# A change to a kernel

A Trainium2 kernel in raw Bass. Each change is traced through the code before it is run; then its result is given, and at the end why.

## The inputs

From the reference program:

~~~python
D_MODEL = 1024
BATCH = 1
SEQ = 512
DEPTH = 1
D_MIX = D_MODEL
GLA_WIDTH = D_MIX // 2
GLA_HEADS = 4
GLA_DV = GLA_WIDTH // GLA_HEADS
GLA_DK = GLA_DV // 2
GLA_KW = GLA_HEADS * GLA_DK
GLA_GATE_RANK = 16
GLA_TAU = 16.0
GLA_CHUNK = 64
ATT_WIDTH = D_MIX - GLA_WIDTH
ATT_HEADS = 8
ATT_HD = ATT_WIDTH // ATT_HEADS
ROT_DIM = ATT_HD // 4
ROPE_THETA = 500000.0
DILATED_PATTERNS = ((128, 1), (512, 4), (2048, 16))
ATT_BLOCK = 128
D_FF = 2816
EPS = 1e-6
IN_SIZES = (GLA_KW, GLA_KW, GLA_WIDTH, GLA_WIDTH, GLA_GATE_RANK, ATT_WIDTH, ATT_WIDTH, ATT_WIDTH)
D_IN = GLA_KW * 2 + GLA_WIDTH * 2 + GLA_GATE_RANK + ATT_WIDTH * 3
kernel_name = "hymba_gla_dilated_macaron_layer"
_drawn_inputs = setup_inputs
def setup_inputs(seed: int = 0) -> dict:
    key = jax.random.key(seed)
    ks = jax.random.split(key, 20)
    f32 = jnp.float32
    def nrm(k, shape, fan_in):
        return jax.random.normal(k, shape, f32) * (fan_in ** -0.5)
    def gain(k, shape):
        return 1.0 + 0.02 * jax.random.normal(k, shape, f32)
    x = jax.random.normal(ks[0], (BATCH, SEQ, D_MODEL), f32)
    positions = jnp.broadcast_to(jnp.arange(SEQ, dtype=jnp.int32)[None, :], (BATCH, SEQ))
    return {
        "x": x,
        "positions": positions,
        "ffn1_norm": gain(ks[1], (DEPTH, D_MODEL)),
        "ffn1_w1": nrm(ks[2], (DEPTH, D_MODEL, D_FF), D_MODEL),
        "ffn1_w3": nrm(ks[3], (DEPTH, D_MODEL, D_FF), D_MODEL),
        "ffn1_w2": nrm(ks[4], (DEPTH, D_FF, D_MODEL), D_FF),
        "mix_norm": gain(ks[5], (DEPTH, D_MODEL)),
        "w_in": nrm(ks[6], (DEPTH, D_MODEL, D_IN), D_MODEL),
        "gla_w_a2": nrm(ks[7], (DEPTH, GLA_GATE_RANK, GLA_KW), GLA_GATE_RANK),
        "gla_b_a": 0.01 * jax.random.normal(ks[8], (DEPTH, GLA_KW), f32),
        "gla_out_norm": gain(ks[9], (DEPTH, GLA_WIDTH)),
        "att_out_norm": gain(ks[10], (DEPTH, ATT_WIDTH)),
        "w_out": nrm(ks[11], (DEPTH, D_MIX, D_MODEL), D_MIX),
        "ffn2_norm": gain(ks[12], (DEPTH, D_MODEL)),
        "ffn2_w1": nrm(ks[13], (DEPTH, D_MODEL, D_FF), D_MODEL),
        "ffn2_w3": nrm(ks[14], (DEPTH, D_MODEL, D_FF), D_MODEL),
        "ffn2_w2": nrm(ks[15], (DEPTH, D_FF, D_MODEL), D_FF),
        "final_norm": gain(ks[16], (D_MODEL,)),
    }
def setup_inputs(seed=0):
    import zlib
    import numpy as np
    out = dict(_drawn_inputs(seed))
    spreads = {}
    factors = {'ffn1_norm': 4.655,
     'gla_b_a': 25.91,
     'gla_out_norm': 156.916,
     'att_out_norm': 87.273,
     'ffn2_norm': 25.359,
     'final_norm': 23.348}
    for name, (base, spread) in spreads.items():
        noise = np.random.default_rng([zlib.crc32(name.encode()), seed]).standard_normal(out[name].shape)
        drawn = base * np.exp(spread * noise) if base else spread * noise
        out[name] = __import__('jax').numpy.asarray(drawn.astype(out[name].dtype))
    for name, factor in factors.items():
        out[name] = (out[name] * factor).astype(out[name].dtype)
    return out
~~~

## The kernel

This version passes the check below. Parts that the changes do not touch are left out, as marked.

~~~python
import math
from contextlib import ExitStack
import numpy as np
import concourse.bass as bass
from concourse import mybir
F32 = mybir.dt.float32
F32R = mybir.dt.float32r
I32 = mybir.dt.int32
U32 = mybir.dt.uint32
ALU = mybir.AluOpType
ACT = mybir.ActivationFunctionType
P = 128
D = 1024
S = 512
KC = D // P
ST = S // P
D_FF = 2816
FT = D_FF // P
PARTS = ((0, 12), (12, 22))
GLA_W, GLA_H, GLA_DV, GLA_DK, GLA_KW, GLA_RANK, CHUNK = 512, 4, 128, 64, 256, 16, 64
ATT_W, ATT_H, HD, ROT = 512, 8, 64, 16
# ... lines 22 to 26 left out
T_GQ, T_GK, T_GR, T_AQ, T_AK, T_GA = 0, 2, 4, 8, 9, 16
UP_W, A_W, V_W = 2 * D, 2 * D, 4 * S
FFN_UNITS = FT + 2 * KC
FFN_TILES = 2 * FT + 2 * KC
MIX_UNITS = 4 + 2 + 2 + 4 + 4
GA_COLS = 32
MIX_TILES = 1 + 16 + 8 + 8
# ... lines 34 to 40 stand in the diff
PAIRS = KC // 2
QUAD = 4 * P
B22_AT, B21_AT, B11_AT, B12_AT = 0, QUAD, 2 * QUAD, 3 * QUAD
UP_AT = {(0, 0): B11_AT, (0, 1): B12_AT, (1, 0): B21_AT, (1, 1): B22_AT}
G_FFN1, G_MIX, G_FFN2, G_FINAL, G_GLA, G_ATT, G_BA = 0, 8, 16, 24, 32, 36, 40
N_GAINS = 42
# ... lines 47 to 53 left out
HALF = S // 2
# ... lines 55 to 59 left out
GLA_BANKS = (0, 1, 4, 5)
ATT_BANKS = (6, 2, 3, 7)
# ... lines 62 to 68 left out
def layer_program(nc, xw_dram, positions, gains_in, up1, down1, w_proj, w_ga, w_v, w_a2, w_o, up2, down2,
                  const_in, masks_in, final_gain, out):
    ctx = ExitStack()
    with ctx:
        def sb(name, shape, dt=F32, scope=ctx):
            return scope.enter_context(nc.sbuf_tensor(name, shape, dt))
        def sem(name):
            return ctx.enter_context(nc.semaphore(name))
        def ffn_hidden(n):
            scope = ExitStack()
            g_hi = sb(f"g_hi{n}", [P, PARTS[0][1], S], F32R, scope)
            g_lo = sb(f"g_lo{n}", [P, PARTS[0][1], S], F32R, scope)
            scope.close()
            return g_hi, g_lo
# ... lines 83 to 89 left out
        v_gla = sb("v_gla", [P, ST, GLA_W], F32, mix_low)
# ... lines 91 to 106 left out
        h_hi, h_lo = h_both[:, 0, :, :], h_both[:, 1, :, :]
        w_hi = [sb(f"w_hi{j}", [P, UP_W], F32R) for j in range(2)]
        w_lo = [sb(f"w_lo{j}", [P, UP_W], F32R) for j in range(2)]
# ... lines 110 to 119 left out
        rstd_tok = sb("rstd_tok", [P, ST])
        nrm = sb("nrm", [P, 3, ST])
# ... lines 122 to 124 left out
        rope_c = sb("rope_c", [P, S])
        rope_s = sb("rope_s", [P, S])
        ones_r = sb("ones_r", [P, P], F32R)
        ang, turn, part = rope_c, snap_gate[0], snap_gate[1]
        ident = const[:, C_ID:C_ID + P]
        ones = const[:, C_ONE:C_ONE + P]
        def ffn_memory(n):
            scope = ExitStack()
            gate = sb(f"gate{n}", [P, S], F32, scope)
            prod = sb(f"prod{n}", [P, S], F32, scope)
            above = ExitStack()
            sums = sb(f"tok_sums{n}", [P, PAIRS, 2, 4, S // 2], F32R, above)
# ... lines 137 to 143 stand in the diff
            return (*hidden_mem[n], gate, prod), token if n == 2 else None
        tok_sums = {}
        ffn_mem = {1: ffn_memory(1)[0]}
        mix = ExitStack()
        gt.append([gt1_0, sb("gt1_1", [P, S], F32, mix)])
# ... lines 149 to 159 left out
        k_tok = sb("k_tok", [P, 2 * ST, P], F32, late)
        k_blocks = sb("k_blocks", [P, 2 * ST, P], F32, late)
# ... lines 162 to 176 left out
        ffn_mem[2], (x_tok, tok_sq, tok_ms, x_blocks) = ffn_memory(2)
        spare_chunk = PARTS[0][1] - 1
        att_sum_halves = h_hi[:, 5, :], h_lo[:, 5, :]
        sum_halves = [(hidden_mem[n][0][:, spare_chunk, :], hidden_mem[n][1][:, spare_chunk, :]) for n in (1, 1, 2)]
        ps = [ctx.enter_context(nc.psum_tensor(f"bank{b}", [P, S], F32)) for b in range(8)]
# ... lines 182 to 184 left out
        warm_zero = sem("warm_zero")
        pos_landed = sem("pos_landed")
        w_in = [sem(f"w_in{j}") for j in range(2)]
        first_round = sem("first_round")
        first_split = sem("first_split")
# ... lines 190 to 204 left out
        w_round = sem("w_round")
        w_split = sem("w_split")
# ... lines 207 to 219 left out
        tile_done = sem("tile_done")
# ... lines 221 to 223 left out
        h_round = sem("h_round")
        h_ready = sem("h_ready")
# ... lines 226 to 285 left out
        gla_spread_done = sem("gla_spread_done")
        og_rows = sem("og_rows")
        gla_half = sem("gla_half")
        unit_done = sem("unit_done")
        gain_landed = sem("gain_landed")
        x_turned = sem("x_turned")
# ... lines 292 to 297 stand in the diff
        tok_root = sem("tok_root")
        tok_rstd = sem("tok_rstd")
        fin_last = sem("fin_last")
        ag_done = sem("ag_done")
        ag_out = sem("ag_out")
        u_done = sem("u_done")
# ... lines 304 to 309 left out
        def first_cols(k):
            return slice(2 * k * P, 2 * (k + 1) * P)
        U_MIX, U_FFN2 = FFN_UNITS, FFN_UNITS + MIX_UNITS
        T_MIX, T_FFN2 = FFN_TILES, FFN_TILES + MIX_TILES
        U_LAST = 2 * FFN_UNITS + MIX_UNITS - KC
        N_UNITS = U_LAST + LAST_UNITS
        T_LAST = 2 * FFN_TILES + MIX_TILES - KC
# ... lines 317 to 321 left out
        def slot_of(u):
            return first_half[u] % 2
# ... lines 324 to 333 left out
        def last_bank(t, half):
            return ps[(4 + 2 * t + half) % 8]
# ... lines 336 to 347 left out
        def head_tiles(p):
            return (o_hi[:, p, :], o_lo[:, p, :]) if p < 2 else (h_hi[:, 4 + p, :], h_lo[:, 4 + p, :])
# ... lines 350 to 355 left out
        def strips(s):
            out, at = [], 0
            for i in ATT_TILES[s % PER_PAIR]:
                out.append((i, slice(at, at + P * (i + 1))))
# ... lines 360 to 462 left out
        def _(act):
# ... lines 464 to 668 left out
            U, T = U_MIX - 1, T_MIX
# ... lines 670 to 742 left out
            def scale_scalar(s):
                act.wait_ge(rden_done, s + 1)
                for e in range(2):
                    if on_scalar(s, e):
                        for i, cols in strips(s):
                            q = stat(s, i, e)
                            strip = probs[s % PROB_BUFS][e][:, cols]
                            ins = nc.scalar.activation(strip, strip, ACT.Copy, scale=rden[:, q:q + 1])
                        ins.then_inc(act_scaled, 1)
# ... lines 752 to 762 left out
            def high_heads(p):
                act.wait_ge(pv_done, PER_PAIR * (p + 1))
                nc.scalar.activation(sq_att[p], ps[6 + p % 2][:], ACT.Square).then_inc(att_squared, 1)
                nc.scalar.activation(head_tiles(p)[0], ps[6 + p % 2][:], ACT.Copy,
                                     scale=gains[:, G_ATT + p, :]).then_inc(att_round, 1)
# ... lines 768 to 796 left out
            nc.scalar.activation(rstd[:], ps[7][:], ACT.Ln, bias=const[:, C_EPS:C_EPS + 1],
                                 scale=1.0 / ATT_W).then_inc(att_ln, 1)
            act.wait_ge(att_ln, 1)
            nc.scalar.activation(rstd[:], rstd[:], ACT.Exp, scale=-0.5).then_inc(att_rstd, 1)
            UO, TO = U + 13, T + 25
# ... lines 802 to 818 left out
            nc.scalar.activation(credit[:], credit[:], ACT.Sqrt)
            for v in range(2, LAST_UNITS):
                for move in MOVES_BEFORE[v]:
                    move_blocks(move)
                act.wait_ge(unit_done, v - 1)
# ... lines 824 to 840 stand in the diff
                cols = slice(q * HALF, q * HALF + HALF)
                nc.scalar.activation(x_tok[:, ST - 1, cols], ffn_mem[2][3][:, cols], ACT.Copy,
                                     scale=nrm[:, 1, ST - 1:ST]).then_inc(fin_last, 1)
            act.wait_ge(fin_last, 2)
            act.dma_start(out[ST - 1][:, HALF:S], x_tok[:, ST - 1, HALF:S]).then_inc(stored, 16)
            act.wait_ge(fin_done, 2 * ST)
            act.dma_start(out[ST - 1][:, S + HALF:D], x_tok[:, ST - 1, S + HALF:D]).then_inc(stored, 16)
        @block.vector
        def _(dve):
            def split(u, i, size):
                dve.wait_ge(w_round, first_half[u] + 1 + 2 * i)
                nc.vector.tensor_tensor(w_lo[slot_of(u)][:, 0:size], raw[u % 2][:, 0:size],
                                        w_hi[slot_of(u)][:, 0:size].bitcast(F32), ALU.subtract).then_inc(w_split, 1)
            def quads(cols):
                return cols.rearrange("p (a f) -> p a f", f=2 * P)
            def add_blocks(u):
# ... lines 857 to 859 left out
                if s:
                    dve.wait_ge(w_split, first_half[sevens[s - 1]] + 2)
                a22, a21 = quads(r[:, B22_AT:B22_AT + QUAD]), quads(r[:, B21_AT:B21_AT + QUAD])
                a11, a12 = quads(r[:, B11_AT:B11_AT + QUAD]), quads(r[:, B12_AT:B12_AT + QUAD])
                nc.vector.tensor_tensor(spare(0, 2), a22, a21, ALU.add).then_inc(w_sums, 1)
                nc.vector.tensor_tensor(spare(4, 6), a11, a21, ALU.add).then_inc(w_sums, 1)
                dve.wait_ge(w_sums, 4 * s + 2)
                nc.vector.tensor_tensor(spare(2, 4), spare(0, 2), a11, ALU.add).then_inc(w_sums, 1)
                dve.wait_ge(w_sums, 4 * s + 3)
                nc.vector.tensor_tensor(spare(6, 8), spare(2, 4), a12, ALU.add).then_inc(w_sums, 1)
            def low_half(m):
# ... lines 871 to 874 left out
                s, hi, lo = sevens.index(u), w_hi[m % 2], w_lo[m % 2]
                if side == 0:
# ... lines 877 to 879 left out
                    dve.wait_ge(w_round, m + 1)
                else:
                    dve.wait_ge(w_round, m + 1)
# ... lines 883 to 885 left out
                nc.vector.tensor_tensor(quads(lo[:, at:at + 2 * QUAD]), spare(4 * side, 4 * side + 4),
                                        quads(hi[:, at:at + 2 * QUAD]).bitcast(F32), ALU.subtract).then_inc(w_split, 1)
# ... lines 888 to 899 left out
            def low_h(count, m, col):
                dve.wait_ge(h_round, count + 1)
                nc.vector.scalar_tensor_tensor(h_lo[:, m, :], x[:, m, 0:S], gains[:, col + m, :],
                                               h_hi[:, m, :].bitcast(F32), ALU.mult, ALU.subtract).then_inc(h_ready, 1)
            def clear_sums():
                nc.vector.memset(sumsq[:], 0.0).then_inc(sq_added, 1)
            def add_square(layer, m):
                dve.wait_ge(sq_done, 8 * (layer - 1) + m + 1)
                dve.wait_ge(sq_added, 9 * (layer - 1) + m + 1)
                nc.vector.tensor_tensor(sumsq[:], sumsq[:], square[:], ALU.add).then_inc(sq_added, 1)
# ... lines 910 to 913 left out
            def root_of_tokens(n, factor):
                dve.wait_ge(rstd_done, n + 1)
                for t in range(ST):
                    tok = slice(t * P, (t + 1) * P)
                    ins = nc.vector.tensor_tensor_reduce(out=sumsq[:, tok], in0=rstd[:, tok], in1=ident, scale=factor,
                                                         scalar=0.0, op0=ALU.mult, op1=ALU.add,
                                                         accum_out=rstd_tok[:, t:t + 1])
                ins.then_inc(tok_diag, 1)
# ... lines 922 to 947 left out
            def ffn(layer, base, tbase, g_hi, g_lo, gate, prod, next_gain):
                gb = FT * (layer // 2)
                for kind, u0, t0, n, a in ffn_phases(base, tbase):
# ... lines 951 to 1029 left out
                    def down(i, j):
                        m = 2 * i + j
                        dve.wait_ge(tile_done, t0 + m + 1)
# ... lines 1033 to 1035 left out
                        nc.vector.scalar_tensor_tensor(x[:, m, 0:S], prod[:], 0.5, x[:, m, 0:S],
                                                       ALU.mult, ALU.add).then_inc(tile_out, 1)
# ... lines 1038 to 1045 left out
                    if kind == "up":
                        if a == 0:
                            if layer:
                                low_squares(NORM[layer])
                                mean_square(NORM[layer], ps[6][:], D, rstd[:])
# ... lines 1051 to 1060 left out
                    for j in range(2):
                        if j and layer == 0 and a:
                            dve.wait_ge(ga_in, 16)
                            nc.vector.tensor_tensor(w_gate[:], raw_ga[:],
                                                    gains[:, G_MIX:G_MIX + KC, :].broadcast_to([P, KC, GA_COLS]),
                                                    ALU.mult).then_inc(ga_scaled, 1)
                            dve.wait_ge(wa2_round, 1)
                            nc.vector.tensor_tensor(wa2_lo[:], wa2[:], wa2_hi[:].bitcast(F32),
# ... lines 1069 to 1075 stand in the diff
                else:
                    dve.wait_ge(w_round, 1)
                nc.vector.tensor_tensor(w_lo[0][:, first_cols(m)], x[:, m, S:S + 2 * P],
                                        w_hi[0][:, first_cols(m)].bitcast(F32),
                                        ALU.subtract).then_inc(first_split if m < KC - 1 else w_split, 1)
                low_h(m, m, G_FFN1)
            split(1, 0, unit_size(1))
            for m in range(1, KC):
# ... lines 1084 to 1086 left out
                nc.vector.tensor_tensor(sumsq[:], sumsq[:], first_squares[m], ALU.add).then_inc(first_sum, 1)
# ... lines 1088 to 1091 left out
            def chain(ins):
                steps[0] += 1
                ins.then_inc(dve_step, 1)
                dve.wait_ge(dve_step, steps[0])
            mean_square(1, ps[6][:], D, rstd[:])
# ... lines 1097 to 1100 left out
            U, T = U_MIX - 1, T_MIX
            def query_tile(w, t):
                dve.wait_ge(tile_done, t + 1)
# ... lines 1104 to 1108 left out
            def project(unit, tile, t):
                for w in range(2):
                    dve.wait_ge(tile_done, t + w + 1)
                    nc.vector.tensor_tensor(projT[:, tile + w, :], ps[2 * ((unit + 1) % 2) + w][:], rstd[:],
                                            ALU.mult).then_inc(tile_out, 1)
            def values_out(values, banks, t0):
                dve.wait_ge(tok_diag, 1)
                for t in range(ST):
                    dve.wait_ge(tile_done, t0 + t + 1)
                    nc.vector.tensor_scalar(values[:, t, :], ps[banks[t]][:], rstd_tok[:, t:t + 1], None,
                                            ALU.mult).then_inc(tile_out, 1)
            def rotate(n):
# ... lines 1121 to 1126 left out
                half = ROT // 2
                shuffled = (square, sumsq)[n % 2]
                nc.vector.stream_shuffle(shuffled[:], projT[:, t, :],
                                         [(c + half) % ROT if c < ROT else c for c in range(32)]).then_inc(rope_shuf, 1)
                dve.wait_ge(rope_shuf, n + 1)
                nc.vector.tensor_tensor(shuffled[:], shuffled[:], rope_s[:], ALU.mult).then_inc(rope_sin, 1)
            def rotated(n):
# ... lines 1134 to 1136 left out
                nc.vector.tensor_tensor(projT[:, t, :], projT[:, t, :], (square, sumsq)[n % 2][:],
                                        ALU.add).then_inc(rope_done, 1)
            def mask_scores(s):
                for e in range(2):
# ... lines 1141 to 1143 left out
                    for i, cols in strips(s):
                        q = stat(s, i, e)
                        ins = nc.vector.tensor_tensor_reduce(
# ... lines 1147 to 1149 left out
                    ins.then_inc(s_masked, 1)
            def split_quarter(u, q):
                cols = slice(q * S, q * S + S)
                if q < 3:
                    dve.wait_ge(quarter_round, q + 1)
                else:
                    dve.wait_ge(w_round, first_half[u] + 1)
                ins = nc.vector.tensor_tensor(w_lo[slot_of(u)][:, cols], raw[u % 2][:, cols],
# ... lines 1158 to 1160 left out
            def scale_probs(s):
# ... lines 1162 to 1166 left out
                for e in range(2):
                    if not on_scalar(s, e):
                        for i, cols in strips(s):
                            q = stat(s, i, e)
                            strip = probs[s % PROB_BUFS][e][:, cols]
                            ins = nc.vector.tensor_scalar(strip, strip, rden[:, q:q + 1], None, ALU.mult)
# ... lines 1173 to 1178 left out
            def add_heads(p):
# ... lines 1180 to 1182 left out
                nc.vector.tensor_tensor(sq_att[0], sq_att[0], sq_att[p], ALU.add).then_inc(att_summed, 1)
# ... lines 1184 to 1187 left out
            def gla_cumsum(p):
                dve.wait_ge(log_done, p + 1)
                chain(nc.vector.scalar_tensor_tensor(gt[0][p][:], gt[0][p][:], 0.0, gt[1][p][:], ALU.min, ALU.subtract))
                nc.vector.tensor_tensor_scan(gt[1][p][:], masks[:, M_SCAN:M_SCAN + S], gt[0][p][:], 0.0,
                                             ALU.mult, ALU.add).then_inc(b_done, 1)
# ... lines 1193 to 1207 left out
            def gla_scores_out(g, bank):
                dve.wait_ge(ag_done, g + 1)
                nc.vector.copy_predicated(att_g[g][:], masks[:, M_TRI:M_TRI + S].bitcast(U32),
                                          ps[bank][:]).then_inc(ag_out, 1)
            def gla_states():
                dve.wait_ge(u_done, 2 * (NCH - 1))
                for c in range(NCH - 1):
                    for p in range(2):
                        u = ps[4 + 2 * p + c % 2][:, (c // 2) * P:(c // 2 + 1) * P]
                        if c == 0:
                            ins = nc.vector.tensor_copy(state[p][:, 1, :], u)
                        else:
                            dve.wait_ge(state_done, 2 * c + p - 1)
                            ins = nc.vector.scalar_tensor_tensor(
                                state[p][:, c + 1, :], state[p][:, c, :],
                                gt[0][p][:, c * CHUNK + CHUNK - 1:c * CHUNK + CHUNK], u, ALU.mult, ALU.add)
                        ins.then_inc(state_done, 1)
# ... lines 1225 to 1246 left out
            def add_tokens(t, half):
                cols = slice(half * S, half * S + S)
                dve.wait_ge(tile_done, T_LAST + 2 * t + half + 1)
                dve.wait_ge(x_moved, 16 * MOVES)
                nc.vector.scalar_tensor_tensor(x_tok[:, t, cols], last_bank(t, half)[:], rstd_tok[:, t:t + 1], x_tok[:, t, cols],
                                               ALU.mult, ALU.add).then_inc(tok_added, 1)
            def first_mean(t):
                dve.wait_ge(tok_squared, 2 * t + 1)
                nc.vector.tensor_scalar(tok_ms[:, t:t + 1], tok_sq[:, 2 * t:2 * t + 1], 1.0 / D, EPS,
# ... lines 1256 to 1267 stand in the diff
                chain(nc.vector.scalar_tensor_tensor(z, y, v, y, ALU.mult, ALU.mult))
                chain(nc.vector.scalar_tensor_tensor(z, z, 1.5, y, ALU.add, ALU.mult))
                nc.vector.scalar_tensor_tensor(y, z, -2.0, v, ALU.mult, ALU.mult).then_inc(tok_rstd, 1)
            def scale_tokens(t, lo, hi):
                cols = slice(lo, hi)
                dve.wait_ge(tok_rstd, t + 1)
                nc.vector.scalar_tensor_tensor(quarters(x_tok[:, t, cols]), quarters(x_tok[:, t, cols]),
                                               nrm[:, 1, t:t + 1], final_gains(lo, hi), ALU.mult, ALU.mult).then_inc(fin_done, 1)
            def token_norm(spare):
                for t in range(2):
                    add_tokens(t, 0)
                    add_tokens(t, 1)
                    first_mean(t)
                dve.wait_ge(gain_landed, 16)
                for t in range(2):
                    token_rstd(t)
                    scale_tokens(t, 0, S)
                    scale_tokens(t, S, D)
                add_tokens(2, 0)
                add_tokens(2, 1)
# ... lines 1288 to 1300 stand in the diff
            dve.wait_ge(masks_landed, 16)
            for g in range(GLA_H):
                nc.vector.memset(att_g[g][:], 0.0).then_inc(dve_step, 1)
            steps[0] += GLA_H
            query_tile(1, T + 2)
            split_next(U + 1, 0)
# ... lines 1307 to 1319 left out
            nc.vector.tensor_tensor(rope_c[:], rope_c[:], rstd[:], ALU.mult).then_inc(rope_scaled, 1)
# ... lines 1321 to 1324 left out
            for p in range(2):
                dve.wait_ge(gla_ready, 3 * p + 1)
                nc.vector.transpose(k_blocks[:, ST * p:ST * (p + 1), :],
# ... lines 1328 to 1338 left out
            for t in range(ST):
                dve.wait_ge(tile_done, T + 13 + t + 1)
                nc.vector.tensor_scalar(x[:, 2 * t:2 * t + 2, S:S + 2 * P],
                                        ps[(2, 3, 0, 1)[t]][:].rearrange("p (a f) -> p a f", a=2),
                                        rstd_tok[:, t:t + 1], None, ALU.mult).then_inc(tile_out, 1)
# ... lines 1344 to 1394 left out
            UO, TO = U + 13, T + 25
# ... lines 1396 to 1434 left out
        def _(pe):
# ... lines 1436 to 1439 left out
            def tile_of(slot, w, bank, order=range(KC), wait=None, base=0, hidden_g=None, col_of=proj_col):
                m_hi, m_lo = hidden_g or (h_hi, h_lo)
                for pos, k in enumerate(order):
                    if wait is not None:
                        pe.wait_ge(wait, base + pos + 1)
                    col = col_of(w, k) if hidden_g is None else k * P
                    last = product(ps[bank][:], w_hi[slot][:, col:col + P], w_lo[slot][:, col:col + P],
                                   m_hi[:, k, :], m_lo[:, k, :], pos == 0, pos == len(order) - 1)
                last.then_inc(tile_done, 1)
            def channel_sums(n, bank):
# ... lines 1450 to 1452 left out
                nc.tensor.matmul(ps[bank][:], ones_r[:], high, start=True, stop=False)
                nc.tensor.matmul(ps[bank][:], ones_r[:], low, start=False, stop=True).then_inc(sums_done, 1)
            def ffn(layer, base, tbase, g_hi, g_lo, gate, prod):
                gb, sums = FT * (layer // 2), tok_sums[1 + layer // 2]
                for kind, u0, t0, n, a in ffn_phases(base, tbase):
                    if in_tokens(layer, kind, a):
                        continue
                    def eight(f):
                        first = layer and a == 0 and f == 0
                        pe.wait_ge(w_split, split_count(u0 + f))
                        for w in range(2):
# ... lines 1464 to 1466 left out
                            tile_of(slot_of(u0 + f), w, 2 * (f % 2) + w, wait=h_ready if first and w == 0 else None,
# ... lines 1468 to 1472 left out
                    def seven(f):
                        s, t, m = sevens.index(u0 + f), t0 + 2 * f, first_half[u0 + f]
                        gates, ups = ps[2 * (f % 2)], ps[2 * (f % 2) + 1]
                        left, right = slice(0, HALF), slice(HALF, S)
                        def term(out, side, at, tokens, start=False):
                            hi, lo = w_hi[(m + side) % 2], w_lo[(m + side) % 2]
                            for p in range(PAIRS):
                                cols, both = slice(at + p * P, at + p * P + P), tokens(p)
                                nc.tensor.matmul(out, hi[:, cols], both[:, 0, :], start=start and p == 0, stop=False,
                                                 skip_group_check=True)
                                nc.tensor.matmul(out, hi[:, cols], both[:, 1, :], start=False, stop=False,
                                                 skip_group_check=True)
                                last = nc.tensor.matmul(out, lo[:, cols], both[:, 0, :], start=False, stop=p == PAIRS - 1,
                                                        skip_group_check=True)
                            return last
                        def block(odd, half):
                            return lambda p: h_both[:, :, 2 * p + odd, half]
# ... lines 1490 to 1495 left out
                        pe.wait_ge(w_split, m + 1)
# ... lines 1497 to 1501 left out
                        pe.wait_ge(w_split, m + 2)
                        pe.wait_ge(snap_taken, 4 * s + 3)
                        term(ups[:, left], 1, QUAD, summed(2)).then_inc(term_done, 1)
                        term(gates[:, right], 1, 2 * QUAD, block(1, right)).then_inc(tile_done, 1)
                        pe.wait_ge(snap_taken, 4 * s + 4)
                        term(ups[:, left], 1, 0, summed(3)).then_inc(tile_done, 1)
                    def first_unit():
                        def weights_ready(k, own, whole):
                            if k < KC - 1:
# ... lines 1511 to 1536 stand in the diff
                            col = up_col(w, k)
                            nc.tensor.matmul(ps[bank][:], w_hi[slot][:, col:col + P], h_hi[:, k, :],
                                             start=k == 0, stop=False)
                            nc.tensor.matmul(ps[bank][:], w_hi[slot][:, col:col + P], h_lo[:, k, :],
                                             start=False, stop=False)
                        split()
                        for k in range(KC):
                            col = up_col(w, k)
                            last = nc.tensor.matmul(ps[bank][:], w_lo[slot][:, col:col + P], h_hi[:, k, :],
                                                    start=False, stop=k == KC - 1)
                        last.then_inc(tile_done, 1)
                    def second_unit():
                        late_low(1, 0, 2, lambda: pe.wait_ge(w_round, 2), lambda: pe.wait_ge(w_split, 2))
                        for k in range(KC):
                            col = up_col(1, k)
                            last = product(ps[3][:], w_hi[1][:, col:col + P], w_lo[1][:, col:col + P],
                                           h_hi[:, k, :], h_lo[:, k, :], k == 0, k == KC - 1)
                            if k == KC // 2 - 1:
                                channel_sums(0, 6)
                        last.then_inc(tile_done, 1)
                    def down(i, j, first=False):
                        t = t0 + 2 * i + j
                        pe.wait_ge(w_split, first_half[u0 + j] + 1 + 2 * i)
                        pe.wait_ge(tile_out, t + BANK_CREDIT - 1)
                        tile_of(slot_of(u0 + j), 0, 4 + j, order=range(parts[a]), wait=g_ready if first else None,
                                base=gb + a, hidden_g=(g_hi, g_lo))
# ... lines 1563 to 1569 left out
                    down(0, 0, first=True)
                    down(0, 1)
                    with pe.Fori(1, n // 2) as i:
                        for j in range(2):
                            down(i, j)
# ... lines 1575 to 1581 stand in the diff
            tile_of(slot_of(U_MIX), 0, 0, wait=h_ready, base=8)
            pe.wait_ge(ga_scaled, 1)
            for k in range(KC):
                g = k % 4
                last = nc.tensor.matmul(ps[4][GA_COLS * g:GA_COLS * (g + 1), :], w_gate[:, k, :], x[:, k, 0:S],
                                        start=k < 4, stop=k >= 4)
            last.then_inc(tile_done, 1)
            pe.wait_ge(sq_added, 9)
            channel_sums(1, 6)
            U, T = U_MIX - 1, T_MIX
            tile_of(slot_of(U_MIX), 1, 1)
            def project(unit, t, n_before):
                pe.wait_ge(w_split, split_count(U + unit))
                pe.wait_ge(tile_out, BANK_CREDIT + n_before + 1)
                for w in range(2):
                    tile_of(slot_of(U + unit), w, 2 * ((unit + 1) % 2) + w)
            def project_values(unit, half, banks, free):
                slot = slot_of(U + unit)
                pe.wait_ge(w_split, split_count(U + unit))
                for t in range(ST):
                    if half == 0:
                        free(t)
                    tok = slice(t * P, (t + 1) * P)
                    for k in range(4):
                        c = 4 * half + k
                        cols = slice(k * S, (k + 1) * S)
                        last = product(ps[banks[t]][:], h_hi[:, c, tok], h_lo[:, c, tok],
                                       w_hi[slot][:, cols], w_lo[slot][:, cols], c == 0, c == KC - 1)
                    if half:
                        last.then_inc(tile_done, 1)
                if half == 0:
                    last.then_inc(v_half, 1)
            def gla_scores(p, banks):
                for c in range(NCH):
                    tok = slice(c * CHUNK, (c + 1) * CHUNK)
                    out = slice(CHUNK * (c % 2), CHUNK * (c % 2) + CHUNK)
                    for e in range(2):
                        r = GLA_DK * e
                        last = nc.tensor.matmul(ps[banks[e]][out, tok], projT[r:r + GLA_DK, T_GK + p, tok],
                                                projT[r:r + GLA_DK, T_GQ + p, tok], start=True, stop=True)
                        if c == NCH - 1:
                            last.then_inc(ag_done, 1)
            def gla_adds():
                pe.wait_ge(tile_out, BANK_CREDIT + T + 13)
                pe.wait_ge(k_moved, 16 * MOVES)
                for c in range(NCH - 1):
                    rows = slice(CHUNK * (c % 2), CHUNK * (c % 2) + CHUNK)
                    for p in range(2):
                        for hh in range(2):
                            g = 2 * p + hh
                            last = nc.tensor.matmul(
                                ps[4 + 2 * p + c % 2][hh * GLA_DK:(hh + 1) * GLA_DK, (c // 2) * P:(c // 2 + 1) * P],
                                k_tok[rows, ST * p + c // 2, hh * GLA_DK:(hh + 1) * GLA_DK],
                                v_gla[rows, c // 2, g * P:(g + 1) * P], start=True, stop=True)
                        last.then_inc(u_done, 1)
            def gla_within(p, turn):
                for t in range(ST):
                    for e in ((1, 0) if turn else (0, 1)):
                        g, rows = 2 * p + (e ^ turn), slice(CHUNK * e, CHUNK * e + CHUNK)
                        tok = slice(t * P + CHUNK * e, t * P + CHUNK * e + CHUNK)
                        for side in range(2):
                            dv = slice(side * CHUNK, side * CHUNK + CHUNK)
                            last = nc.tensor.matmul(ps[4 + g][dv, tok], v_gla[rows, t, g * P + side * CHUNK:
                                                                              g * P + side * CHUNK + CHUNK],
                                                    att_g[g][rows, tok], start=t == 0 and turn == 0, stop=turn == 1,
                                                    skip_group_check=True)
                        if turn and t == ST - 1:
                            last.then_inc(og_done, 1)
            def gla_across(p):
                for c in range(1, NCH):
                    tok = slice(c * CHUNK, (c + 1) * CHUNK)
                    for e in range(2):
                        r = GLA_DK * e
                        for side in range(2):
                            dv = slice(side * CHUNK, side * CHUNK + CHUNK)
                            last = nc.tensor.matmul(ps[4 + 2 * p + e][dv, tok], state[p][r:r + GLA_DK, c, dv],
                                                    projT[r:r + GLA_DK, T_GQ + p, tok],
                                                    start=False, stop=False, skip_group_check=True)
                        if c == NCH - 1:
                            last.then_inc(og_rows, 1)
# ... lines 1662 to 1760 left out
            def weigh_values(s):
# ... lines 1762 to 1769 left out
                for i, cols in strips(s):
                    for j in range(i + 1):
                        for e in range(2):
                            h, at = 2 * p + e, cols.start + j * P
                            last = nc.tensor.matmul(ps[6 + p % 2][HD * e:HD * (e + 1), i * P:(i + 1) * P],
                                                    att_values(j, h), probsT[s % 2][e][:, at:at + P],
                                                    start=j == 0, stop=j == i, skip_group_check=True)
                last.then_inc(pv_done, 1)
            UO, TO = U + 13, T + 25
            def chunk(m, k, bank, hi, lo, first, last):
                w, slot = m % 2, slot_of(UO + m // 2)
                col = (w * KC + k) * P
                return product(ps[bank][:], w_hi[slot][:, col:col + P], w_lo[slot][:, col:col + P], hi, lo, first, last)
            def gla_part(m, half):
                if half == 0:
                    pe.wait_ge(w_split, split_count(UO + m // 2))
# ... lines 1786 to 1791 left out
                for k in (2 * half, 2 * half + 1):
                    if m == 0:
                        pe.wait_ge(cat_ready, k + 1)
                    ins = chunk(m, k, GLA_BANKS[m % 4], cat_hi[:, k, :], cat_lo[:, k, :], k == 0, k == 3)
                if half:
                    ins.then_inc(gla_part_done, 1)
            def heads_part(m, pairs):
                if m >= 4 and pairs[0] == 0:
                    pe.wait_ge(att_part, m - 3)
                for p in pairs:
# ... lines 1802 to 1804 left out
                    ins = chunk(m, 4 + p, ATT_BANKS[m % 4], hi, lo, p == 0, p == 3)
                    if m == KC - 1 and p == 2:
                        ins.then_inc(h_free, 1)
                if pairs[-1] == 3:
                    ins.then_inc(tile_done, 1)
# ... lines 1810 to 1836 left out
            for m in range(4, KC):
                gla_part(m, 0)
                gla_part(m, 1)
                heads_part(m, range(4))
            ffn(2, U_FFN2, T_FFN2, *ffn_mem[2])
            g_hi, g_lo = ffn_mem[2][0:2]
            def last_product(t, half, k):
                tok, slot, col = slice(t * P, (t + 1) * P), slot_of(U_LAST + k // 2), k % 2 * D + half * S
                return product(last_bank(t, half)[:], g_hi[:, k, tok], g_lo[:, k, tok], w_hi[slot][:, col:col + S],
                               w_lo[slot][:, col:col + S], k == 0, k == LAST_KC - 1)
            pe.wait_ge(tile_out, BANK_CREDIT + T_LAST - 2 * LAST_KC)
            for k in range(LAST_KC - STAIR):
                if k % 2 == 0:
                    pe.wait_ge(w_split, split_count(U_LAST + k // 2))
                pe.wait_ge(g_ready, FT + PARTS[1][0] + k + 1)
                for t in range(ST):
                    if k == 0 and t >= 2:
                        pe.wait_ge(tile_out, BANK_CREDIT + T_LAST - 2 * (3 - t))
                    for half in range(2):
                        ins = last_product(t, half, k)
                if k % 2:
                    ins.then_inc(unit_done, 1)
            pe.wait_ge(w_split, split_count(U_LAST + LAST_UNITS - 2))
            pe.wait_ge(g_ready, 2 * FT)
            for t in range(2):
                for half in range(2):
                    for k in (LAST_KC - 4, LAST_KC - 3):
# ... lines 1864 to 1873 stand in the diff
    c[:, C_ID:C_ID + P] = np.eye(P)
    c[:, C_ONE:C_ONE + P] = 1.0
    dist = (S - P + row)[:, None] - np.arange(S)[None, :]
    seen = sum(((dist >= 0) & (dist % d == 0) & (dist // d <= w // d)).astype(np.float64) for w, d in PATTERNS)
    masks = np.zeros((P, N_MASKS), np.float32)
    masks[:, M_STRIP:M_STRIP + S] = np.where(seen > 0, np.log(np.maximum(seen, 1)) / SCORE_SCALE, FAR)
    tri = (row[:, None] // CHUNK == row[None, :] // CHUNK) & (row[:, None] <= row[None, :])
    masks[:, M_TRI:M_TRI + S] = np.tile(tri, (1, ST))
# ... lines 1882 to 1891 left out
def kernel(x, positions, ffn1_norm, ffn1_w1, ffn1_w3, ffn1_w2, mix_norm, w_in, gla_w_a2, gla_b_a, gla_out_norm,
# ... lines 1893 to 1895 left out
    def col(v):
# ... lines 1897 to 1913 left out
    d2b = np.asarray(ffn2_w2)[0][PARTS[1][0] * P:].reshape(LAST_UNITS, 2, P, D).transpose(0, 2, 1, 3)
    d2b = d2b.reshape(LAST_UNITS, P, 2 * D)
    arrays = {
        "xw": np.concatenate([np.asarray(x)[0].T.reshape(KC, P, S), first], axis=2),
        "positions": np.asarray(positions).reshape(1, S),
        "gains": np.concatenate([col(v) for v in (ffn1_norm, mix_norm, ffn2_norm, final_norm, gla_out_norm,
# ... lines 1920 to 1930 left out
        "final_gain": np.asarray(final_norm).reshape(1, D),
# ... lines 1932 to 1935 left out
    out = nc.dram_tensor("out", (ST, P, D), F32, kind="ExternalOutput").ap()
# ... lines 1937 to 1941 left out
~~~

## The check

Each version is built for the chip and then run in the instruction-level simulator with its race detector on. The run must end, and the outputs must be finite and agree with the reference within bounds. A version can fail by a data race, a semaphore race, a deadlock, NaN or inf, wrong values, a read of memory that it has not written, or a refusal by the build. The simulator fills memory that was never written with NaN and refuses most reads of bytes that still belong to an earlier tile. The race detector takes semaphore waits and drains, with what follows from them, as order. Queue order serves between TensorE's matmuls and transposes, except in the row-tile case below; on another engine it does not order a compute instruction's write after an earlier compute instruction's read, whatever the distance. It also counts as data races, when nothing orders them, two engines on one PSUM bank and 32-partition quadrant, reads included; two matmuls from different row tiles of one tiling mode into one bank and quadrant; and two Pool instructions in which different Q7 cores both read or both write the same 16 partitions, the cores being counted from each operand's start partition. A wait on an engine's compute instruction covers its earlier compute instructions. Most reads of SBUF or PSUM bytes last written under another tensor's name are refused, padding included.

## Change 1, to the kernel above

~~~diff
--- before.py
+++ after.py
@@ -34,7 +34,7 @@
 BANK_CREDIT = 4
 LAST_KC = PARTS[1][1] - PARTS[1][0]
 LAST_UNITS, STAIR = LAST_KC // 2, 4
-WARM = 3
+WARM = 9
 SEVEN = {(0, 0): (5, 6, 7, 8, 9, 10, 11), (0, 12): tuple(range(10)), (2, 0): tuple(range(4, 12)),
          (2, 12): tuple(range(10))}
 TOKEN_SUMS = {0: {1: (1,), 2: (2, 3)}, 2: {0: (1,), 1: (2, 3)}}
@@ -137,7 +137,7 @@
             above.close()
             if n == 2:
                 token = (sb("x_tok", [P, ST, D], F32, scope),
-                         sb("tok_sq", [P, 2 * ST], F32, scope), sb("tok_ms", [P, ST], F32, scope),
+                         sb("tok_sq", [P, 2 * ST + 1], F32, scope), sb("tok_ms", [P, ST], F32, scope),
                          sb("x_blocks", [P, ST, D], F32, scope))
             scope.close()
             tok_sums[n] = sums
@@ -292,6 +292,7 @@
         x_moved = sem("x_moved")
         tok_added = sem("tok_added")
         tok_weighed = sem("tok_weighed")
+        quarter_done = sem("quarter_done")
         tok_squared = sem("tok_squared")
         tok_bias = sem("tok_bias")
         tok_double = sem("tok_double")
@@ -824,17 +825,28 @@
                 split(U_LAST + v, 0, UP_W)
             junk = (square, sumsq)
             for t in range(ST):
-                for half in range(2):
+                for half in range(1 if t == ST - 1 else 2):
                     n = 2 * t + half
                     act.wait_ge(tok_added, n + 1)
                     if n >= 2:
                         act.wait_ge(tok_squared, n - 1)
                     nc.scalar.activation(junk[half][:], x_tok[:, t, half * S:half * S + S], ACT.Square,
                                          accum_out=tok_sq[:, n:n + 1]).then_inc(tok_squared, 1)
-                act.wait_ge(tok_squared, 2 * t + 2)
-                act.wait_ge(tok_bias, t + 1)
-                nc.scalar.activation(nrm[:, 1, t:t + 1], tok_sq[:, 2 * t + 1:2 * t + 2], ACT.Sqrt,
-                                     bias=tok_ms[:, t:t + 1], scale=1.0 / D).then_inc(tok_root, 1)
+                if t < ST - 1:
+                    act.wait_ge(tok_squared, 2 * t + 2)
+                    act.wait_ge(tok_bias, t + 1)
+                    nc.scalar.activation(nrm[:, 1, t:t + 1], tok_sq[:, 2 * t + 1:2 * t + 2], ACT.Sqrt,
+                                         bias=tok_ms[:, t:t + 1], scale=1.0 / D).then_inc(tok_root, 1)
+            for q in range(2):
+                act.wait_ge(tok_added, 2 * ST + q)
+                act.wait_ge(tok_squared, 2 * ST - 2)
+                nc.scalar.activation(junk[1][:, q * HALF:(q + 1) * HALF],
+                                     x_tok[:, ST - 1, S + q * HALF:S + (q + 1) * HALF], ACT.Square,
+                                     accum_out=tok_sq[:, 2 * ST - 1 + q:2 * ST + q]).then_inc(tok_squared, 1)
+            act.wait_ge(tok_squared, 2 * ST + 1)
+            act.wait_ge(tok_bias, ST + 1)
+            nc.scalar.activation(nrm[:, 1, ST - 1:ST], tok_sq[:, 2 * ST:2 * ST + 1], ACT.Sqrt,
+                                 bias=tok_ms[:, ST - 1:ST], scale=1.0 / D).then_inc(tok_root, 1)
             act.wait_ge(tok_rstd, ST)
             act.wait_ge(tok_weighed, 1)
             for q in range(2):
@@ -1069,7 +1081,7 @@
                                                     ALU.subtract).then_inc(wa2_split, 1)
                         down(n // 2 - 1, j)
             nc.vector.memset(credit[:], 0.0).then_inc(tile_out, BANK_CREDIT)
-            nc.vector.memset(rope_c[:], 0.0).then_inc(warm_zero, 1)
+            nc.vector.memset(rope_c[:, 0:P], 0.0).then_inc(warm_zero, 1)
             for m in range(KC):
                 if m < KC - 1:
                     dve.wait_ge(first_round, m + 1)
@@ -1256,12 +1268,28 @@
                                         ALU.mult, ALU.add).then_inc(tok_bias, 1)
                 nc.vector.tensor_scalar(nrm[:, 0, t:t + 1], tok_sq[:, 2 * t:2 * t + 1], -2.0 / D, -2.0 * EPS,
                                         ALU.mult, ALU.add).then_inc(tok_double, 1)
+            def add_quarter(q):
+                cols, bank = slice(S + q * HALF, S + (q + 1) * HALF), last_bank(ST - 1, 1)
+                if q:
+                    dve.wait_ge(tile_done, T_LAST + 2 * ST)
+                else:
+                    dve.wait_ge(quarter_done, 1)
+                nc.vector.scalar_tensor_tensor(x_tok[:, ST - 1, cols], bank[:, q * HALF:(q + 1) * HALF],
+                                               rstd_tok[:, ST - 1:ST], x_tok[:, ST - 1, cols],
+                                               ALU.mult, ALU.add).then_inc(tok_added, 1)
+            def third_mean():
+                v, ms, part = nrm[:, 0, ST - 1:ST], tok_ms[:, ST - 1:ST], tok_sq[:, 2 * ST - 1:2 * ST]
+                dve.wait_ge(tok_squared, 2 * ST)
+                dve.wait_ge(tok_bias, ST)
+                nc.vector.scalar_tensor_tensor(ms, part, 1.0 / D, ms, ALU.mult, ALU.add).then_inc(tok_bias, 1)
+                dve.wait_ge(tok_double, ST)
+                nc.vector.scalar_tensor_tensor(v, part, -2.0 / D, v, ALU.mult, ALU.add).then_inc(tok_double, 1)
             def token_rstd(t):
-                one = slice(t, t + 1)
+                one, end = slice(t, t + 1), t == ST - 1
                 v, y, z = nrm[:, 0, one], nrm[:, 1, one], nrm[:, 2, one]
-                dve.wait_ge(tok_squared, 2 * t + 2)
-                dve.wait_ge(tok_double, t + 1)
-                chain(nc.vector.scalar_tensor_tensor(v, tok_sq[:, 2 * t + 1:2 * t + 2], -2.0 / D, v,
+                dve.wait_ge(tok_squared, 2 * t + 2 + end)
+                dve.wait_ge(tok_double, t + 1 + end)
+                chain(nc.vector.scalar_tensor_tensor(v, tok_sq[:, 2 * t + 1 + end:2 * t + 2 + end], -2.0 / D, v,
                                                      ALU.mult, ALU.add))
                 chain(nc.vector.reciprocal(v, v))
                 dve.wait_ge(tok_root, t + 1)
@@ -1288,13 +1316,15 @@
                 first_mean(2)
                 token_rstd(2)
                 scale_tokens(2, 0, S)
+                scale_tokens(2, S, D)
                 add_tokens(3, 0)
+                add_quarter(0)
+                first_mean(3)
+                add_quarter(1)
+                third_mean()
                 dve.wait_ge(tok_added, 2 * ST - 1)
                 nc.vector.tensor_tensor(quarters(spare[:]), quarters(x_tok[:, ST - 1, 0:S]), final_gains(0, S),
                                         ALU.mult).then_inc(tok_weighed, 1)
-                first_mean(3)
-                add_tokens(3, 1)
-                scale_tokens(2, S, D)
                 token_rstd(3)
                 scale_tokens(3, S, S + HALF)
                 scale_tokens(3, S + HALF, D)
@@ -1511,26 +1541,23 @@
                                 pe.wait_ge(own, k + 1)
                             else:
                                 pe.wait_ge(whole, 1)
-                        for pos in range(KC + 1):
-                            if pos < KC:
-                                weights_ready(pos, first_round, w_round)
-                                pe.wait_ge(h_round, pos + 1)
-                                for w in range(2):
-                                    col = (2 * pos + w) * P
-                                    nc.tensor.matmul(ps[4 + w][:], w_hi[0][:, col:col + P], h_hi[:, pos, :],
-                                                     start=pos == 0, stop=False)
-                            if pos:
-                                k = pos - 1
-                                weights_ready(k, first_split, w_split)
-                                pe.wait_ge(h_ready, k + 1)
-                                for w in range(2):
-                                    col = (2 * k + w) * P
-                                    nc.tensor.matmul(ps[4 + w][:], w_hi[0][:, col:col + P], h_lo[:, k, :],
-                                                     start=False, stop=False)
-                                    last = nc.tensor.matmul(ps[4 + w][:], w_lo[0][:, col:col + P], h_hi[:, k, :],
-                                                            start=False, stop=k == KC - 1)
-                                    if k == KC - 1:
-                                        last.then_inc(tile_done, 1)
+                        for k in range(KC):
+                            weights_ready(k, first_round, w_round)
+                            pe.wait_ge(h_round, k + 1)
+                            for w in range(2):
+                                col = (2 * k + w) * P
+                                nc.tensor.matmul(ps[4 + w][:], w_hi[0][:, col:col + P], h_hi[:, k, :],
+                                                 start=k == 0, stop=False)
+                            weights_ready(k, first_split, w_split)
+                            pe.wait_ge(h_ready, k + 1)
+                            for w in range(2):
+                                col = (2 * k + w) * P
+                                nc.tensor.matmul(ps[4 + w][:], w_hi[0][:, col:col + P], h_lo[:, k, :],
+                                                 start=False, stop=False)
+                                last = nc.tensor.matmul(ps[4 + w][:], w_lo[0][:, col:col + P], h_hi[:, k, :],
+                                                        start=False, stop=k == KC - 1)
+                                if k == KC - 1:
+                                    last.then_inc(tile_done, 1)
                     def late_low(slot, w, bank, rounded, split):
                         rounded()
                         for k in range(KC):
@@ -1575,7 +1602,7 @@
             parts = {a: b - a for a, b in PARTS}
             pe.wait_ge(warm_zero, 1)
             for _ in range(WARM):
-                nc.tensor.matmul(ps[7][:], rope_c[:, 0:P], rope_c[:], start=True, stop=True)
+                nc.tensor.matmul(ps[7][:, 0:P], rope_c[:, 0:P], rope_c[:, 0:P], start=True, stop=True)
             ffn(0, 0, 0, *ffn_mem[1])
             pe.wait_ge(w_split, split_count(U_MIX))
             pe.wait_ge(tile_out, BANK_CREDIT + T_MIX - 1)
@@ -1864,10 +1891,22 @@
                         last_product(t, half, k)
             pe.wait_ge(w_split, split_count(U_LAST + LAST_UNITS - 1))
             for t in range(ST):
-                for half in range(2):
+                for half in range(1 if t == ST - 1 else 2):
                     for k in range(LAST_KC - (2 if t < 2 else 4), LAST_KC):
                         ins = last_product(t, half, k)
                     ins.then_inc(tile_done, 1)
+            for q in range(2):
+                for k in range(LAST_KC - 4, LAST_KC):
+                    tok, slot = slice((ST - 1) * P, ST * P), slot_of(U_LAST + k // 2)
+                    cols = slice(k % 2 * D + S + q * HALF, k % 2 * D + S + (q + 1) * HALF)
+                    out = last_bank(ST - 1, 1)[:, q * HALF:(q + 1) * HALF]
+                    nc.tensor.matmul(out, g_hi[:, k, tok], w_hi[slot][:, cols], start=False, stop=False,
+                                     skip_group_check=True)
+                    nc.tensor.matmul(out, g_hi[:, k, tok], w_lo[slot][:, cols], start=False, stop=False,
+                                     skip_group_check=True)
+                    ins = nc.tensor.matmul(out, g_lo[:, k, tok], w_hi[slot][:, cols], start=False,
+                                           stop=k == LAST_KC - 1, skip_group_check=True)
+                ins.then_inc(tile_done if q else quarter_done, 1)
 def _constants():
     c = np.zeros((P, N_CONST), np.float32)
     row = np.arange(P)
~~~

### Trace

1. The hunks in order.
 - `WARM` goes from 3 to 9.
 - `tok_sq2` grows from 8 to 9 fp32 columns.
 - New semaphore `quarter_done`.
 - Scalar tail: row tile 3 squares half 0 whole and half 1 as two 256-column quarters. Touches `tok_sq` columns 7 and 8, `tok_squared`, `tok_bias`, `tok_root`, `junk[1]`.
 - Warm memset covers only `rope_c[:, 0:P]`.
 - New `add_quarter` and `third_mean`; `token_rstd` gets `end`.
 - `token_norm` is reordered.
 - `first_unit` loses its one-step skew; banks 4 and 5.
 - Warm matmuls shrink to 128 columns of bank 7.
 - Tail matmuls of row tile 3, half 1 are split by column halves, with `quarter_done` and `tile_done`.

2. Warm-up. The memset writes `rope_c[:, 0:P]` and increments `warm_zero`. The matmul reads `rope_c[:, 0:P]` for both operands after `pe.wait_ge(warm_zero, 1)`. Are unwritten columns read? No: both operands are the same 128 written columns, and the output is `ps[7][:, 0:P]`. Each matmul has `start=True, stop=True`, so nine of them leave nothing that matters. Later writers of `rope_c` stand in lines left out; the reading engine and its place in the program are unchanged.

3. `first_unit`. For k=0 it waits for `first_round` 1 and `h_round` 1, issues two high matmuls with `start=True` on banks 4 and 5, then waits for `first_split` 1 and `h_ready` 1. For k=7 it waits on `w_round` 1 and `w_split` 1, and the last low matmul has `stop=True`. Per bank there is one start and one stop. The tile increments come at k=7 for w=0 and w=1, two as before. Could the wait on `h_ready` k+1 before `h_round` k+2 form a cycle? In the printed lines `low_h` waits only on `h_round` for the same m, and the split waits on weight rounding. Neither needs PE, so it closes.

4. `tok_sq` indices. q=0 writes column 2·4−1+0 = 7, q=1 writes column 8. The tensor has 9 columns, so this is in bounds. `third_mean` reads column 7 after `tok_squared` ≥ 8. `token_rstd(3)` reads column 2·3+1+1 = 8 after `tok_squared` ≥ 9. The Sqrt reads column 8 after `tok_squared` ≥ 9. Both columns are written before they are read. Growth is 4 bytes per partition before padding.

5. Counts of the Scalar/Vector exchange.
 - `tok_added`: tiles 0 to 2 give 6, `add_tokens(3, 0)` gives 7, `add_quarter(0)` 8, `add_quarter(1)` 9.
 - Scalar at n=6 waits for `tok_added` 7 and `tok_squared` 5, and brings `tok_squared` to 7. q=0 waits for 8 and `tok_squared` 6, giving 8. q=1 waits for 9, giving 9.
 - `first_mean(3)` waits for `tok_squared` 7. That needs only `tok_added` 7, already issued, so there is no cycle.
 - `third_mean` waits for `tok_squared` 8 and `tok_bias` 4, then makes `tok_bias` 5 and `tok_double` 5. Scalar waits for `tok_bias` 5 and Vector for `tok_double` 5.
 - `tok_root` reaches 4, as `token_rstd(3)` needs.
 The loops meet.

6. Does Scalar overwrite `junk[1]` unordered? The last write of whole `junk[1]` was n=5, which is `tok_squared` 6, and both quarters wait for 2·ST−2 = 6. The quarters write disjoint columns. Closed.

7. Values in the mean. `tok_ms` after `first_mean(3)` holds part0/D+EPS; `third_mean` adds column 7 over D; Sqrt adds column 8 over D. The `v` side has the matching −2/D terms. The sum covers 512+256+256 columns. Correct.

8. `fin_done` order. `scale_tokens(2, S, D)` moves earlier but is still the sixth increment (four, then 2 low, 2 high). It waits for `tok_rstd` 3, which `token_rstd(2)` just gave. The two scales for tile 3 give 7 and 8, and Scalar waits for 2·ST = 8. The weighing still waits for `tok_added` ≥ 7, and Scalar still waits for `tok_weighed` 1.

9. PE tail. `LAST_KC` is 10 and `STAIR` 4, so k=0..5 of tile 3 are accumulated earlier with k=0 starting the group. The new loop does k=6..9 for q=0, then for q=1, all `start=False`. Tile increments: 3·2+1 = 7 in the loop, plus 1 for q=1, which makes the T_LAST+8 that `add_quarter(1)` awaits. For each q the three products hi·hi, hi·lo and lo·hi are present. The arithmetic is right.

10. Which bank do the quarters use? `last_bank(3, 1)` is `ps[(4 + 2 * t + half) % 8]` = ps[11 % 8] = ps[3]. Both quarters are columns of that one bank: q=0 at 0:256 and q=1 at 256:512, partitions 0 to 127. When q=0 ends, `ins.then_inc(tile_done if q else quarter_done, 1)` raises `quarter_done`. PE then issues the twelve q=1 matmuls into `last_bank(ST - 1, 1)[:, 256:512]` with no `pe.wait_ge` between them.

11. What does Vector do meanwhile? `add_quarter(0)` does `dve.wait_ge(quarter_done, 1)` and reads `bank[:, 0:256]` of ps[3]. It is ordered after the q=0 matmuls only. Is it ordered after the q=1 matmuls? That needs `tile_done` at T_LAST+8, which only the `if q` branch waits for. Are the q=1 matmuls ordered after the read? PE has no wait on `tok_added` or anything else there. Neither direction is ordered.

12. Do disjoint columns save it? The Trainium skill's PSUM page says a TensorE write and a VectorE read of one bank and 32-partition quadrant collide even at disjoint columns. The check counts the same thing as a data race. All four quadrants are shared here. The kernel's `seven` shows the contrast: after `term_done` on `ups` PE works in `gates`, another bank, and returns to `ups` only after `snap_taken` 4s+4.

13. Could another wait order it by accident? Vector's program before `add_quarter(0)` has `add_tokens(3, 0)`, which waits for `tile_done` T_LAST+7. That comes from tile 3, half 0, before either quarter. The Scalar waits reach PE only through earlier counts. Nothing covers q=1.

14. Ranking. The waits resolve, the indices are in bounds and the sums are right, so no deadlock, unwritten read or wrong formula precedes the fault. Bank 3 is written by TensorE for the second quarter while Vector may be reading the first, on every schedule unordered. The forecast is a data race of the PSUM-bank kind at `add_quarter(0)` against the q=1 matmuls.

Verdict before the run: it fails with a data race (chance of passing: 4 in 100).

### Result

The version failed with a data race.

~~~text
PsumBankConflict: PSUM bank conflict (core 0): DVE READ(bank3) and the earlier PE WRITE(bank3) both use PSUM bank 3, partitions 0-31, and nothing orders them: the earlier instruction is PE instruction #5647 and engine DVE is only synchronized with PE instructions through #5635.
Prior Instruction I-10213 :  PE Matmult out=[dt.float32@bank3_set+256:[[512, 128], [1, 256]]] in=[dt.float32r@w_hi1_set+1792:[[2048, 128], [1, 256]], dt.float32r@g_lo2_set+4992:[[6144, 128], [1, 128]]] start_tensor_calc=False stop_tensor_calc=True tile_size=(128, 128) tile_position=(0, 0)  update:S[tile_done]++1
Current Instruction I-4258 : DVE TensorScalarPtr wait:S[quarter_done]>=1 out=[dt.float32@x_tok_set+3584:[[4096, 128], [1, 256]]] in=[dt.float32@bank3_set:[[512, 128], [1, 256]], dt.float32@rstd_tok_set+3:[[4, 128], [1, 1]], dt.float32@x_tok_set+3584:[[4096, 128], [1, 256]]] op0=AluOpType.mult reverse0=False op1=AluOpType.add reverse1=False apply_transpose=False is_tensor_scalar_addr=False is_scalar_tensor_tensor=True is_tensor_tensor_scan=False negate_second_output=False  update:S[tok_added]++1
~~~

## Why change 1 failed

Another version passed the same check. Against the failing version:

~~~diff
--- before.py
+++ after.py
@@ -1269,14 +1269,14 @@
                 nc.vector.tensor_scalar(nrm[:, 0, t:t + 1], tok_sq[:, 2 * t:2 * t + 1], -2.0 / D, -2.0 * EPS,
                                         ALU.mult, ALU.add).then_inc(tok_double, 1)
             def add_quarter(q):
-                cols, bank = slice(S + q * HALF, S + (q + 1) * HALF), last_bank(ST - 1, 1)
+                out = x_tok[:, ST - 1, S + q * HALF:D]
                 if q:
                     dve.wait_ge(tile_done, T_LAST + 2 * ST)
+                    dve.wait_ge(tok_added, 2 * ST)
                 else:
                     dve.wait_ge(quarter_done, 1)
-                nc.vector.scalar_tensor_tensor(x_tok[:, ST - 1, cols], bank[:, q * HALF:(q + 1) * HALF],
-                                               rstd_tok[:, ST - 1:ST], x_tok[:, ST - 1, cols],
-                                               ALU.mult, ALU.add).then_inc(tok_added, 1)
+                nc.vector.scalar_tensor_tensor(out, last_bank(0 if q else ST - 1, 1)[:, q * HALF:S],
+                                               rstd_tok[:, ST - 1:ST], out, ALU.mult, ALU.add).then_inc(tok_added, 1)
             def third_mean():
                 v, ms, part = nrm[:, 0, ST - 1:ST], tok_ms[:, ST - 1:ST], tok_sq[:, 2 * ST - 1:2 * ST]
                 dve.wait_ge(tok_squared, 2 * ST)
@@ -1870,7 +1870,8 @@
             def last_product(t, half, k):
                 tok, slot, col = slice(t * P, (t + 1) * P), slot_of(U_LAST + k // 2), k % 2 * D + half * S
                 return product(last_bank(t, half)[:], g_hi[:, k, tok], g_lo[:, k, tok], w_hi[slot][:, col:col + S],
-                               w_lo[slot][:, col:col + S], k == 0, k == LAST_KC - 1)
+                               w_lo[slot][:, col:col + S], k == 0,
+                               k == LAST_KC - (STAIR + 1 if t == ST - 1 and half else 1))
             pe.wait_ge(tile_out, BANK_CREDIT + T_LAST - 2 * LAST_KC)
             for k in range(LAST_KC - STAIR):
                 if k % 2 == 0:
@@ -1896,11 +1897,13 @@
                         ins = last_product(t, half, k)
                     ins.then_inc(tile_done, 1)
             for q in range(2):
+                if q:
+                    pe.wait_ge(tok_added, 2)
                 for k in range(LAST_KC - 4, LAST_KC):
                     tok, slot = slice((ST - 1) * P, ST * P), slot_of(U_LAST + k // 2)
                     cols = slice(k % 2 * D + S + q * HALF, k % 2 * D + S + (q + 1) * HALF)
-                    out = last_bank(ST - 1, 1)[:, q * HALF:(q + 1) * HALF]
-                    nc.tensor.matmul(out, g_hi[:, k, tok], w_hi[slot][:, cols], start=False, stop=False,
+                    out = last_bank(0 if q else ST - 1, 1)[:, q * HALF:(q + 1) * HALF]
+                    nc.tensor.matmul(out, g_hi[:, k, tok], w_hi[slot][:, cols], start=q == 1 and k == LAST_KC - 4, stop=False,
                                      skip_group_check=True)
                     nc.tensor.matmul(out, g_hi[:, k, tok], w_lo[slot][:, cols], start=False, stop=False,
                                      skip_group_check=True)
~~~

`last_bank(ST - 1, 1)` is `ps[(4 + 6 + 1) % 8]`, bank 3, for both quarters. PE ends q=0 with `quarter_done` and, with no wait, issues the q=1 group into columns 256:512 of that bank: 4 values of k times 3 matmuls, 12 in all. `add_quarter(0)` waits only for `quarter_done` and reads columns 0:256. The message agrees: DVE is synchronized through PE #5635, and #5647, twelve later, is the q=1 matmul with k=9 that increments `tile_done`. Before the change, `add_tokens(3, 1)` read this bank only after `tile_done` reached `T_LAST` + 8, when every write was done.

The repair cures it. The q=1 group goes to `last_bank(0, 1)`, bank 5, opens with its own `start`, and waits for `tok_added` 2, after tile 0's reads. `add_quarter(0)` now takes all of bank 3, which brings in the k=0 to 5 partial sum of columns 256:512, closed by the new stop expression in `last_product`. `add_quarter(1)` adds bank 5's part after `tok_added` 8.

The deciding rule is the stated check, matched by the message: two engines on one bank and quadrant, reads included. The Trainium skill's PSUM page says disjoint columns still collide, raising `PSUM_COLLISION` and mostly giving the reader wrong data, so a chip would be harmed if the accesses overlap (not run).

The trace in hindsight. The forecast was right. Steps 10 and 11 decided it, and step 12 supplied the rule against disjoint columns. The twelve unordered q=1 matmuls counted in step 10 equal 5647 − 5635. Step 1 is false in one name: it says "`tok_sq2` grows", while the code allocates `sb("tok_sq", ...)`. Step 2 is false where it says that the later writers of `rope_c` stand in left-out lines: one is printed, `nc.vector.tensor_tensor(rope_c[:], rope_c[:], rstd[:], ALU.mult)`; the verdict does not rest on it. The numbers recounted in steps 4, 5, 8 and 9 hold: columns 7 and 8, `tok_added` 9, `fin_done` 8, `tile_done` `T_LAST` + 8. The comparison with `seven` in step 12 leans on readers in left-out lines. The passing version keeps the warm-up of nine narrower matmuls, the unskewed `first_unit` and the `tok_sq` columns, so the simulator accepts those.

To carry over. When a PSUM tile's last accumulation is split by columns so that another engine can read the first part early, check that the later matmuls target another bank, or that a wait separates them from the read; disjoint columns of one bank and quadrant do not help.
